# A change to a kernel

A Trainium2 kernel in Tile. Each change is traced through the code before it is run; then its result is given, and at the end why.

## The inputs

From the reference program:

~~~python
D_MODEL = 1024
BATCH = 1
SEQ = 1024
DEPTH = 2
PLE_DIM = 256
HEAD_DIM = 64
DA_HEADS = 4
DA_V = 2 * HEAD_DIM
DA_QK = DA_HEADS * 2 * HEAD_DIM
DA_WIDTH = DA_HEADS * DA_V
MLA_HEADS = 8
MLA_NOPE = 64
MLA_ROPE = 32
MLA_V = 64
MLA_Q_RANK = 256
MLA_KV_RANK = 128
MLA_WIDTH = MLA_HEADS * MLA_V
SW_HEADS = 8
SW_KV_HEADS = 2
SW_GROUP = SW_HEADS // SW_KV_HEADS
SW_WINDOW = 128
SW_WIDTH = SW_HEADS * HEAD_DIM
N_BRANCHES = 3
REL_BUCKETS = 32
REL_MAX_DIST = 128
BIAS_HEADS = DA_HEADS + SW_HEADS
Q_BLOCK = 128
ROPE_THETA = 10000.0
EPS = 1e-6
NEG = -1e30
IN_SIZES = (DA_QK, DA_QK, DA_WIDTH, DA_WIDTH,
            MLA_Q_RANK, MLA_KV_RANK, MLA_ROPE, MLA_WIDTH,
            SW_HEADS * HEAD_DIM, SW_KV_HEADS * HEAD_DIM, SW_KV_HEADS * HEAD_DIM, SW_WIDTH,
            N_BRANCHES * D_MODEL)
IN_TOTAL = sum(IN_SIZES)
kernel_name = "hybrid_diffattn_mla_swa_gated_merge"
_drawn_inputs = setup_inputs
def setup_inputs(seed: int = 0) -> dict:
    key = jax.random.key(seed)
    ks = jax.random.split(key, 24)
    f32 = jnp.float32
    def nrm(k, shape, scale):
        return jax.random.normal(k, shape, f32) * scale
    def gain(k, shape):
        return 1.0 + 0.05 * jax.random.normal(k, shape, f32)
    start = jax.random.randint(ks[2], (BATCH, 1), 0, 4096, dtype=jnp.int32)
    positions = start + jnp.arange(SEQ, dtype=jnp.int32)[None, :]
    return {
        "x": nrm(ks[0], (BATCH, SEQ, D_MODEL), 1.0),
        "p": nrm(ks[1], (DEPTH, BATCH, SEQ, PLE_DIM), 1.0),
        "positions": positions,
        "rel_bias": nrm(ks[3], (REL_BUCKETS, BIAS_HEADS), 0.3),
        "norm_pre": gain(ks[4], (DEPTH, D_MODEL)),
        "norm_post": gain(ks[5], (DEPTH, D_MODEL)),
        "w_in": nrm(ks[6], (DEPTH, D_MODEL, IN_TOTAL), D_MODEL ** -0.5),
        "da_lambda": nrm(ks[7], (DEPTH, 4, HEAD_DIM), 0.1),
        "da_subln": gain(ks[8], (DEPTH, DA_V)),
        "mla_q_norm": gain(ks[9], (DEPTH, MLA_Q_RANK)),
        "mla_w_qb": nrm(ks[10], (DEPTH, MLA_Q_RANK, MLA_HEADS * (MLA_NOPE + MLA_ROPE)), MLA_Q_RANK ** -0.5),
        "mla_kv_norm": gain(ks[11], (DEPTH, MLA_KV_RANK)),
        "mla_w_kvb": nrm(ks[12], (DEPTH, MLA_KV_RANK, MLA_HEADS * (MLA_NOPE + MLA_V)), MLA_KV_RANK ** -0.5),
        "sw_sinks": nrm(ks[13], (DEPTH, SW_HEADS), 0.5),
        "w_br_a": nrm(ks[14], (DEPTH, DA_WIDTH, D_MODEL), DA_WIDTH ** -0.5),
        "w_br_b": nrm(ks[15], (DEPTH, MLA_WIDTH, D_MODEL), MLA_WIDTH ** -0.5),
        "w_br_c": nrm(ks[16], (DEPTH, SW_WIDTH, D_MODEL), SW_WIDTH ** -0.5),
        "w_out": nrm(ks[17], (DEPTH, D_MODEL, D_MODEL), D_MODEL ** -0.5),
        "w_ple_gate": nrm(ks[18], (DEPTH, D_MODEL, D_MODEL), D_MODEL ** -0.5),
        "w_ple_proj": nrm(ks[19], (DEPTH, PLE_DIM, D_MODEL), PLE_DIM ** -0.5),
    }
def setup_inputs(seed=0):
    import zlib
    import numpy as np
    out = dict(_drawn_inputs(seed))
    spreads = {}
    factors = {'mla_q_norm': 6.614, 'mla_kv_norm': 3.902, 'sw_sinks': 8.0}
    for name, (base, spread) in spreads.items():
        noise = np.random.default_rng([zlib.crc32(name.encode()), seed]).standard_normal(out[name].shape)
        drawn = base * np.exp(spread * noise) if base else spread * noise
        out[name] = __import__('jax').numpy.asarray(drawn.astype(out[name].dtype))
    for name, factor in factors.items():
        out[name] = (out[name] * factor).astype(out[name].dtype)
    return out
~~~

## The kernel

This version passes the check below. Parts that the changes do not touch are left out, as marked.

~~~python
import math
from contextlib import ExitStack
import numpy as np
import concourse.bacc as _bacc
import concourse.bass as bass
import concourse.tile as tile
from concourse import mybir
from concourse.bass_utils import run_bass_kernel_spmd
F32 = mybir.dt.float32
F32R = mybir.dt.float32r
I32 = mybir.dt.int32
AF = mybir.ActivationFunctionType
ALU = mybir.AluOpType
AX = mybir.AxisListType
P = 128
S = 1024
D = 1024
DEPTH = 2
KT = D // P
# ... lines 20 to 22 left out
FILL = (3, 2, 2, 1, 1, 5, 3)
BANKS = dict(mm=3, av=1, sc=2, tr=2)
OFF = dict(aq=0, ak=512, av=1024, az=1536, bq=2048, bkv=2304, bkr=2432, bz=2464,
# ... lines 26 to 47 left out
class Builder:
    def __init__(self, tc, ctx, io):
        self.tc, self.nc, self.ctx, self.io = tc, tc.nc, ctx, io
        self.n = 0
    def uid(self, s):
        self.n += 1
        return f"{s}_{self.n}"
# ... lines 55 to 57 left out
    def copy(self, eng, out, in_, scale=None):
# ... lines 59 to 70 left out
    def split(self, H, L, src, he="a", le="v", scale=None):
        nc = self.nc
        self.copy(he, H, src, scale)
        h = H.bitcast(F32)
        if scale is None:
            (nc.vector if le == "v" else nc.gpsimd).tensor_tensor(L, src, h, ALU.subtract)
        else:
            nc.vector.scalar_tensor_tensor(L, src, scale, h, ALU.mult, ALU.subtract)
    def keep(self, ins):
        return self.tc.keep_in_program_order(ins)
    def mm(self, ps, terms):
        n = len(terms)
        for i, (w, x) in enumerate(terms):
            self.nc.tensor.matmul(ps, w, x, start=i == 0, stop=i == n - 1)
    def setup(self):
        nc, io = self.nc, self.io
        cp = self.pool("const")
        self.cp = cp
        self.big = self.pool("big")
# ... lines 90 to 124 left out
        self.ps = self.pool("psum", space=bass.MemoryType.PSUM)
        self.dr = self.pool("dram", space=bass.MemoryType.DRAM)
        self.xT_d = self.dr.tile([D, S], F32, name="xT_d")
        self.o_d = {(l, b): self.dr.tile([512, S], F32, name=f"o_d{l}{b}")
                    for l in range(DEPTH) for b in "abc"}
        self.g_d = self.dr.tile([3 * D, S], F32, name="g_d")
        self.z_d = {(l, b): self.dr.tile([512, S], F32, name=f"z_d{l}{b}")
# ... lines 132 to 136 left out
        self.vecs = [{"pre": pre[l]} for l in range(DEPTH)]
    def setup_vecs(self):
        nc, io, cp = self.nc, self.io, self.cp
# ... lines 140 to 150 left out
    def setup_lambda(self, tp):
        nc, io = self.nc, self.io
        for l in range(DEPTH):
# ... lines 154 to 160 left out
            sm = tp.tile([P, 2], F32, tag="sm", name=f"sm{l}")
# ... lines 162 to 168 left out
            sub = self.cp.tile([P, 1], F32, name=f"sub{l}")
# ... lines 170 to 240 left out
    def load_raw(self, src, pool=None, bufs=2, tag="w"):
        kt, n = src.shape[0] // P, src.shape[1]
        raw = (pool or self.w).tile([P, kt, n], F32, tag=tag + "r", bufs=bufs, name=self.uid("wr"))
        self.nc.sync.dma_start(raw, src.rearrange("(k p) n -> p k n", p=P))
        return raw
    def load_w(self, src, arr=None, le="v", pool=None, bufs=2, tag="w"):
        pool = pool or self.w
        kt, n = src.shape[0] // P, src.shape[1]
        raw = self.W0.pop(0) if self.W0 else self.load_raw(src, pool, bufs, tag)
        if arr is not None:
            return arr(raw)
        H = pool.tile([P, kt, n], F32R, tag=tag + "H", bufs=bufs, name=self.uid("wH"))
        L = pool.tile([P, kt, n], F32R, tag=tag + "L", bufs=bufs, name=self.uid("wL"))
        with self.tc.high_priority():
            self.split(H, L, raw, he="a", le=le)
        return H, L
    def psum(self, tag):
        return self.ps.tile([P, 512], F32, tag=tag, bufs=BANKS[tag],
                            name=self.uid(tag))
# ... lines 260 to 270 left out
    def unit(self, W, kts, rhs, evac, c0=0, halves=(0, 1), m=P, tag="mm"):
        H, L = W
        for hf in halves:
            ps = self.psum(tag)
            yield from self.group(ps[:m], kts, lambda kt: (H[:, kt, c0:c0 + m], L[:, kt, c0:c0 + m]),
                                  lambda kt: rhs[hf][kt])
            with self.tc.high_priority():
                evac(hf, ps)
            yield
    def big_tiles(self):
        return [[tuple(self.big.tile([P, 512], F32R, tag="big", bufs=32, name=self.uid("big"))
                       for _ in range(2)) for kt in range(KT)] for hf in range(2)]
    def win(self, l, c, n=P):
        return self.io["w_in"][l][:, c:c + n]
# ... lines 285 to 292 left out
    def fill(self, n):
        while n > 0 and self.fillers:
            self.started = self.fillers[0]
            try:
                next(self.fillers[0])
                n -= 1
            except StopIteration:
                self.fillers.pop(0)
    def drain(self, *gens):
        if self.fillers and self.fillers[0] is self.started and self.started not in gens:
            gens = (self.started, *gens)
        for g in gens:
            for _ in g:
                pass
            if g in self.fillers:
                self.fillers.remove(g)
    @staticmethod
    def by_halves(*units):
        for hf in range(2):
            for u in units:
                for _ in range(5):
                    next(u)
        for u in units:
            next(u, None)
    def weave(self, gen, n):
        for _ in gen:
            self.fill(n)
    def sq_add(self, pool, st, src, eng="g"):
        nc = self.nc
        if st is None:
            acc = pool.tile([P, 512], F32, tag="acc", bufs=2, name=self.uid("acc"))
            nc.scalar.activation(acc, src, AF.Square)
            return acc
        sq = pool.tile([P, 512], F32, tag="sq", bufs=2, name=self.uid("sq"))
        nc.scalar.activation(sq, src, AF.Square)
        (nc.gpsimd if eng == "g" else nc.vector).tensor_tensor(st, st, sq, ALU.add)
        return st
    def rstd(self, pool, acc, n):
        nc = self.nc
        ps = self.psum("tr")
# ... lines 333 to 335 left out
        st = pool.tile([P, 4], F32, tag="rs", bufs=2, name=self.uid("rs"))
        nc.scalar.activation(st, ps[:, 0:4], AF.Sqrt, bias=self.eps, scale=1.0 / n)
        nc.vector.reciprocal(st, st)
        dg = pool.tile([P, 4, P], F32, tag="dg", bufs=1, name=self.uid("dg"))
        rs = self.psum("tr")
        for t in range(4):
            nc.vector.tensor_scalar(dg[:, t], self.ident, st[:, t:t + 1], None, ALU.mult)
# ... lines 343 to 345 left out
    def norm_split(self, pool, x, w, rs, H, L, he="a", le="v"):
# ... lines 347 to 349 left out
        self.split(H, L, m, he, le)
    def entry(self):
        nc = self.nc
        w = self.vecs[0]["pre"]
        self.hT = self.big_tiles()
        pl = self.pe
        for hf in range(2):
            xs = self.x0[hf * 4:hf * 4 + 4]
            for x in xs:
                sq = pl.tile([P, D], F32, tag="xsq", bufs=1, name=self.uid("xsq"))
                st = pl.tile([P, 2], F32, tag="xst", bufs=4, name=self.uid("xst"))
                nc.scalar.activation(sq, x, AF.Square, accum_out=st[:, 0:1])
                nc.scalar.activation(st[:, 0:1], st[:, 0:1], AF.Sqrt, bias=self.eps, scale=1.0 / D)
                nc.vector.reciprocal(st[:, 1:2], st[:, 0:1])
                nc.vector.tensor_scalar(x, x, st[:, 1:2], None, ALU.mult)
            for kt in range(KT):
                ps = self.psum("sc" if kt % 2 else "tr")
# ... lines 367 to 369 left out
                H, L = self.hT[hf][kt]
                wk = w[:, kt:kt + 1]
                nc.scalar.activation(H, ps, AF.Copy, scale=wk)
                nc.vector.scalar_tensor_tensor(L, ps, wk, H.bitcast(F32), ALU.mult, ALU.subtract)
    def z_unit(self, l, b, j):
        W = self.load_w(self.win(l, OFF[b + "z"] + j * P))
        def evac(hf, ps):
            st = self.zp.tile([P, 512], F32, tag="zs", bufs=2, name=self.uid("zs"))
            self.copy("a", st, ps)
            self.nc.sync.dma_start(
                self.z_d[l, b][j * P:(j + 1) * P, hf * 512:(hf + 1) * 512], st)
        yield from self.unit(W, KT, self.hT, evac)
    def g_unit(self, l, bi, j):
        W = self.load_w(self.win(l, OFF["g"] + bi * D + j * P))
        def evac(hf, ps):
            st = self.zp.tile([P, 512], F32, tag="zs", bufs=2, name=self.uid("zs"))
            self.copy("a", st, ps)
            r0 = bi * D + j * P
            self.nc.sync.dma_start(self.g_d[r0:r0 + P, hf * 512:(hf + 1) * 512], st)
        yield from self.unit(W, KT, self.hT, evac)
    def stack_q(self, pool, l, c, tiles):
        W = self.load_w(self.win(l, c))
        def evac(hf, ps):
            sl = slice(hf * 512, hf * 512 + 512)
            for m in range(2):
                self.split(tiles[m][0:64, sl], tiles[m][64:128, sl], ps[m * 64:m * 64 + 64], scale=0.125)
        yield from self.unit(W, KT, self.hT, evac)
    def stack_k(self, pool, l, c, tiles, swapped):
        W = self.load_w(self.win(l, c))
        def evac(hf, ps):
            sl = slice(hf * 512, hf * 512 + 512)
            for m in range(2):
                self.split(tiles[m][0:64, sl], tiles[m][64:128, sl], ps[m * 64:m * 64 + 64])
# ... lines 403 to 408 stand in the diff
            vT = pool.tile([P, 512], F32, tag="vT", bufs=1, name=self.uid("vT"))
            self.copy("a", vT, ps)
            tr = self.psum("tr")
            for t in range(4):
                self.nc.tensor.transpose(tr[:, t * P:(t + 1) * P], vT[:, t * P:(t + 1) * P], self.ident)
            put(hf, tr.rearrange("p (t d) -> p t d", t=4))
        yield from self.unit(W, KT, self.hT, evac)
    def put_rows(self, pool, l, b, R):
        n = R.shape[1]
        tr = self.psum("tr")
        self.nc.tensor.transpose(tr[:n, 0:P], R, self.ident)
        rt = self.zp.tile([n, P], F32, tag="rt", name=self.uid("rt"))
        self.nc.vector.tensor_copy(rt, tr[:n, 0:P])
        self.nc.sync.dma_start(self.r_d[l, b].rearrange("h (i p) -> (h i) p", p=P), rt)
    def wt_tiles(self, pool, bufs=2):
        return tuple(pool.tile([P, 512], F32R, tag=t, bufs=bufs, name=self.uid(t)) for t in ("wtH", "wtL"))
    def diag_tiles(self, pool):
        self.diag = [tuple(pool.tile([P, 512], F32R, name=self.uid("wd")) for _ in range(2))
                     for _ in range(2)]
# ... lines 428 to 430 left out
    def sw(self, l):
        nc = self.nc
        with ExitStack() as ctx:
            pl = self.pool("sw", ctx)
            sink = pl.tile([P, 8], F32, name=self.uid("sink"))
            nc.gpsimd.dma_start(sink, self.io["sw_sinks"][l:l + 1, :].to_broadcast([P, 8]))
            bias = pl.tile([P, 8, 256], F32, name=self.uid("swb"))
            nc.gpsimd.dma_start(bias, self.bias_ap(4, 8))
            pe = self.pool("swe", ctx, side="right")
            kA = [pe.tile([P, S], F32R, name=self.uid("kA")) for _ in range(2)]
            qs = [pe.tile([P, S], F32R, name=self.uid("q")) for _ in range(2)]
            kB = [pl.tile([P, S], F32R, name=self.uid("kB")) for _ in range(2)]
            qs += [pl.tile([P, S], F32R, name=self.uid("q")) for _ in range(6)]
            Vp = pl.tile([P, 2, 2, 4, P], F32R, name=self.uid("Vp"))
            self.sums = pl.tile([P, 8, 8], F32, name=self.uid("sums"))
            R = pl.tile([P, 8, 8], F32, name=self.uid("R"))
            def put(hf, tr):
                for g in range(2):
                    self.split(Vp[:, g, hf, :, 0:64], Vp[:, g, hf, :, 64:128],
                               tr[:, :, g * 64:(g + 1) * 64])
            self.by_halves(self.stack_k(pl, l, OFF["ck"], kA, kB),
                           self.stack_q(pl, l, OFF["cq"], qs[0:2]))
            self.drain(self.stack_q(pl, l, OFF["cq"] + P, qs[2:4]))
            self.drain(self.v_unit(pl, l, OFF["cv"], put))
            rest = self.later(self.stack_q(pl, l, OFF["cq"] + 2 * P, qs[4:6]),
                              self.stack_q(pl, l, OFF["cq"] + 3 * P, qs[6:8]), front=True)
            late = None
            for g in range(2):
                if g == 1:
                    self.drain(*rest)
# ... lines 461 to 464 left out
                for i in range(8):
                    t = self.sw_tile(l, pl, g, i, bias, sink, qs, kA[g], kB[g], Vp)
                    next(t)
                    self.fill(FILL[0])
                    if late:
                        next(late, None)
                    late = t
            self.fill(FILL[0])
            next(late, None)
            nc.vector.reciprocal(R, self.sums)
            self.put_rows(pl, l, "c", R.rearrange("p h i -> p (h i)"))
            self.fill(FILL[5])
    def sw_tile(self, l, pl, g, i, bias, sink, qs, kA, kB, Vp):
        nc = self.nc
        v = self.vecs[l]
        k0 = 0 if i else P
        w = 256 - k0
        nk = w // P
        pss, mx = [], pl.tile([P, 4], F32, tag="mx", bufs=4, name=self.uid("mx"))
        for c in range(2):
            ps = self.psum("sc").rearrange("p (h k) -> p h k", h=2)
            for hh in range(2):
                q = qs[g * 4 + c * 2 + hh][:, i * P:(i + 1) * P]
                sl = slice((i - 1) * P + k0, (i + 1) * P)
                self.mm(ps[:, hh, k0:], [(q, kA[:, sl]), (q, kB[:, sl])])
            h0 = g * 4 + c * 2
            nc.vector.tensor_tensor(ps[:, :, k0:], ps[:, :, k0:], bias[:, h0:h0 + 2, k0:], ALU.add)
            nc.vector.tensor_reduce(mx[:, 2 * c:2 * c + 2], ps[:, :, k0:], AX.X, ALU.max)
            pss.append(ps)
        sk = sink[:, g * 4:g * 4 + 4]
        st = pl.tile([P, 3, 4], F32, tag="st", bufs=4, name=self.uid("st"))
        nm, sm, es = st[:, 0], st[:, 1], st[:, 2]
        nc.vector.tensor_tensor(mx, mx, sk, ALU.max)
        nc.vector.tensor_scalar(nm, mx, -1.0, None, ALU.mult)
        nc.vector.tensor_tensor(es, sk, mx, ALU.subtract)
        nc.scalar.activation(es, es, AF.Exp)
        e = pl.tile([P, 4, 256], F32, tag="e", bufs=3, name=self.uid("e"))
        for h in range(4):
            nc.scalar.activation(e[:, h, k0:], pss[h // 2][:, h % 2, k0:], AF.Exp,
                                 bias=nm[:, h:h + 1], accum_out=sm[:, h:h + 1])
        nc.vector.tensor_tensor(self.sums[:, g * 4:g * 4 + 4, i], sm, es, ALU.add)
        yield
        terms = []
        for kk in range(nk):
            tr = self.psum("tr")
            for h in range(4):
                self.nc.tensor.transpose(tr[:, h * P:(h + 1) * P], e[:, h, k0 + kk * P:k0 + (kk + 1) * P],
                                    self.ident)
            H, L = self.wt_tiles(pl, 3)
            self.split(H, L, tr)
# ... lines 515 to 517 left out
        av = self.psum("sc" if i % 2 else "av")
        self.mm(av, terms)
        o = self.fold_halves(pl, av, 512)
        nc.sync.dma_start(
            self.o_d[l, "c"][g * 256:(g + 1) * 256, i * P:(i + 1) * P].rearrange("(h d) q -> d h q", d=64),
# ... lines 523 to 538 left out
    def rows(self, pl, n, terms, near, sums):
        nc = self.nc
        ch = self.chunks(n)
        st = pl.tile([P, 2], F32, tag="st", bufs=8, name=self.uid("st"))
        pss = []
        for c, (k0, w) in enumerate(ch):
            ps = self.psum("sc")
            self.mm(ps[:, :w], [(q, k[:, k0:k0 + w]) for q, k in terms])
            near(ps, k0, w)
            nc.vector.tensor_reduce(st[:, c:c + 1], ps[:, :w], AX.X, ALU.max, negate=len(ch) == 1)
            pss.append(ps)
        if len(ch) == 2:
            nc.vector.tensor_reduce(st[:, 0:1], st[:, 0:2], AX.X, ALU.max, negate=True)
        e = pl.tile([P, S], F32, tag="e", bufs=4, name=self.uid("e"))
        for c, (k0, w) in enumerate(ch):
# ... lines 554 to 559 stand in the diff
        av = self.av = self.psum("av")
        self.square_sums(av)
        def add(last):
            for i, (w, x) in enumerate(terms):
                self.nc.tensor.matmul(av[:, 0:256], w, x, start=self.first and not i,
                            stop=last and i == len(terms) - 1)
            self.first = self.first and not terms
            terms.clear()
        self.first = True
        for kp in range(b + 1):
            tr = self.psum("tr")
            if kp == b:
                self.diag.reverse()
            H, L = self.diag[0] if kp == b else self.wt_tiles(pl)
# ... lines 574 to 580 left out
            self.split(H[:, z:], L[:, z:], tr[:, z:])
# ... lines 582 to 585 left out
            yield
# ... lines 587 to 592 left out
                                      self.ones[:, 0:1], start=True, stop=True)
            self.nc.vector.tensor_copy(ms, ps[:, 256:258])
            self.squares = None
    def da(self, l):
        nc = self.nc
        v = self.vecs[l]
        with ExitStack() as ctx:
            pl = self.pool("da", ctx)
            bias = pl.tile([P, 4, 256], F32, name=self.uid("dab"))
            nc.sync.dma_start(bias, self.bias_ap(0, 4))
            heads = []
            self.diag_tiles(pl)
            s0 = pl.tile([P, 4, 8], F32, name=self.uid("s0"))
            ms = pl.tile([P, 4, 8], F32, name=self.uid("ms"))
# ... lines 607 to 623 stand in the diff
            late = iter(())
            for h in range(4):
                nxt = []
                for b in range(4):
                    late = self.da_block(l, pl, h, b, heads[h], bias, late)
                    if not b and h < 3:
                        nxt = self.later(*prep(h + 1), front=True)
                self.drain(*nxt)
            self.weave(late, FILL[1])
            self.square_sums(self.psum("av"))
            f = lambda t: t.rearrange("p h i -> p (h i)")
            s0, ms = f(s0), f(ms)
            nc.vector.reciprocal(s0, s0)
            nc.vector.tensor_tensor(ms, ms, s0, ALU.mult)
            nc.vector.tensor_tensor(ms, ms, s0, ALU.mult)
            nc.scalar.activation(ms, ms, AF.Sqrt, bias=self.eps, scale=1.0 / P)
            nc.vector.reciprocal(ms, ms)
            nc.vector.tensor_tensor(ms, ms, s0, ALU.mult)
            self.put_rows(pl, l, "a", ms)
            self.fill(FILL[6])
    def da_block(self, l, pl, h, b, t, bias, late):
        nc = self.nc
        nlam = self.vecs[l]["nlam"]
        ws = []
        for i in (2 * b, 2 * b + 1):
            n = (i + 1) * P
            es = []
            def near(ps, k0, w):
                a = max(n - 256, k0)
                if a < k0 + w:
# ... lines 654 to 666 stand in the diff
                nc.vector.tensor_tensor(s0, sm[:, 0:1], sm[:, 1:2], ALU.add)
                nc.vector.tensor_tensor(sm[:, 2:3], sm[:, 2:3], sm[:, 3:4], ALU.add)
            else:
                nc.gpsimd.tensor_copy(s0, sm[:, 0:1])
            nc.vector.reciprocal(sm[:, 4:5], sm[:, 2:3])
            nc.vector.scalar_tensor_tensor(sm[:, 5:6], sm[:, 4:5], nlam, s0, ALU.mult, ALU.mult)
            nc.vector.scalar_tensor_tensor(
                e0[:, :n], e1[:, :n], sm[:, 5:6], e0[:, :n], ALU.mult, ALU.add)
            ws.append(e0)
            next(late, None)
            self.fill(FILL[1])
        self.weave(late, FILL[2])
        def vterms(kt, H, L):
            return [(t["VH"][:, kt], H), (t["VH"][:, kt], L), (t["VL"][:, kt], H)]
        def rest():
            yield from self.weighted(pl, ws, b, vterms)
# ... lines 683 to 688 left out
            nc.sync.dma_start(self.o_d[l, "a"][h * P:(h + 1) * P, b * 256:(b + 1) * 256], o)
        return rest()
    def mla(self, l):
        nc, io = self.nc, self.io
        v = self.vecs[l]
        with ExitStack() as ctx:
            pl = self.pool("mla", ctx)
            kH = [pl.tile([P, S], F32R, name=self.uid("kH")) for _ in range(2)]
            kL = [pl.tile([P, S], F32R, name=self.uid("kL")) for _ in range(2)]
            cq = [[tuple(pl.tile([P, 512], F32R, name=self.uid("cq")) for _ in range(2))
                   for _ in range(2)] for _ in range(2)]
            ckv = [[tuple(pl.tile([P, 512], F32R, name=self.uid("ckv")) for _ in range(2))]
                   for _ in range(2)]
            tq = pl.tile([P, S], F32, name=self.uid("tq"))
# ... lines 703 to 706 left out
            with ExitStack() as c2:
                self.mla_entry(l, self.pool("mlan", c2), kH, kL, cq, ckv)
# ... lines 709 to 711 left out
            sums = pl.tile([P, 8, 8, 2], F32, name=self.uid("sums"))
            nc.gpsimd.memset(sums, 0.0)
            self.sums = sums
            def prep(h):
                def arr(raw):
                    H = self.w.tile([P, 2, P], F32R, tag="wH", bufs=2, name=self.uid("wH"))
                    L = self.w.tile([P, 2, P], F32R, tag="wL", bufs=2, name=self.uid("wL"))
                    with self.tc.high_priority():
                        for d0, s0, n in ((0, 0, 96), (96, 80, 16), (112, 64, 16)):
                            self.split(H[:, :, d0:d0 + n], L[:, :, d0:d0 + n], raw[:, :, s0:s0 + n])
                    return H, L
                W = self.load_w(io["mla_w_qb"][l][:, h * 96:(h + 1) * 96], arr)
                qH, qL = (pq.tile([P, S], F32R, tag=t, bufs=2, name=self.uid(t)) for t in ("qH", "qL"))
                def evac_q(hf, ps):
                    sl = slice(hf * 512, hf * 512 + 512)
                    m = pq.tile([P, 512], F32, tag="m", bufs=1, name=self.uid("m"))
                    nc.vector.tensor_tensor(m, ps, tq[:, sl], ALU.mult)
                    self.split(qH[:, sl], qL[:, sl], m)
                yield from self.unit(W, 2, cq, evac_q)
                heads.setdefault(h, {})["q"] = qH, qL
            def prep_kv(h):
                u = h % 2
                vp = pl.tile([P, 8, P], F32R, tag="vp", bufs=2, name=self.uid("vp"))
                def evac_kv(hf, ps):
                    sl = slice(hf * 512, hf * 512 + 512)
                    vT = pl.tile([P, 512], F32, tag="vT", name=self.uid("vT"))
                    self.copy("a", vT, ps)
                    self.split(kH[u][0:64, sl], kL[u][0:64, sl], vT[0:64], le="g")
                    tr = self.psum("tr")
# ... lines 741 to 743 left out
                    t4 = slice(hf * 4, hf * 4 + 4)
                    self.split(vp[:, t4, 0:64], vp[:, t4, 64:128],
                               tr[:, 0:256].rearrange("p (t d) -> p t d", t=4))
                W = self.load_w(io["mla_w_kvb"][l][:, h * P:(h + 1) * P])
                yield from self.unit(W, 1, ckv, evac_kv)
                heads.setdefault(h, {}).update(k=(kH[u], kL[u]), vp=vp)
            self.weave(prep(0), 2)
            self.weave(prep_kv(0), 2)
            late = iter(())
            for h in range(8):
                nxt = []
                for b in range(4):
                    late = self.mla_block(l, pl, h, b, late=late, **heads[h])
                    if b == 1 and h < 7:
                        nxt += self.later(prep(h + 1), front=True)
                    if b == 2 and h < 7:
                        nxt += self.later(prep_kv(h + 1), front=True)
                self.drain(*nxt)
            self.weave(late, FILL[3])
            R = pl.tile([P, 8, 8], F32, name=self.uid("R"))
            nc.vector.tensor_tensor(R, sums[:, :, :, 0], sums[:, :, :, 1], ALU.add)
            nc.vector.reciprocal(R, R)
            self.put_rows(pl, l, "b", R.rearrange("p h i -> p (h i)"))
    def mla_entry(self, l, p2, kH, kL, cq, ckv):
        nc = self.nc
        v = self.vecs[l]
        N = 416
        WH = p2.tile([P, KT, N], F32R, name=self.uid("WH"))
        WL = p2.tile([P, KT, N], F32R, name=self.uid("WL"))
        for c in range(4):
            sl = slice(2 * c, 2 * c + 2)
            raw = self.w.tile([P, 2, N], F32, tag="wr", bufs=2, name=self.uid("wr"))
            nc.sync.dma_start(
                raw, self.io["w_in"][l][c * 256:(c + 1) * 256, OFF["bq"]:OFF["bq"] + N]
                .rearrange("(k p) n -> p k n", p=P))
            self.split(WH[:, sl], WL[:, sl], raw)
        for hf in range(2):
            raws = []
            st = p2.tile([P, 2, 4], F32, tag="st", bufs=2, name=self.uid("st"))
            for t in range(4):
                ps = self.psum("mm")
                sl = slice(t * P, (t + 1) * P)
                self.weave(self.group(ps[:, :N], KT,
                                      lambda kt: tuple(x[:, sl] for x in self.hT[hf][kt]),
                                      lambda kt: (WH[:, kt], WL[:, kt])), 1)
                r = p2.tile([P, 512], F32, tag="raw", bufs=5, name=self.uid("raw"))
                nc.vector.tensor_copy(r[:, :N], ps[:, :N])
                sq = p2.tile([P, 256], F32, tag="sq", bufs=2, name=self.uid("sq"))
                nc.scalar.activation(sq, ps[:, 0:256], AF.Square, accum_out=st[:, 0, t:t + 1])
                nc.scalar.activation(sq[:, 0:P], ps[:, 256:384], AF.Square, accum_out=st[:, 1, t:t + 1])
# ... lines 794 to 803 left out
                raws.append(r)
            for a, n in ((0, 256.0), (1, 128.0)):
                nc.scalar.activation(st[:, a], st[:, a], AF.Sqrt, bias=self.eps, scale=1.0 / n)
            nc.vector.reciprocal(st, st)
            for t in range(4):
                for a, sl in ((0, slice(0, 256)), (1, slice(256, 384))):
                    nc.vector.tensor_scalar(raws[t][:, sl], raws[t][:, sl], st[:, a, t:t + 1], None, ALU.mult)
            for j in range(4):
                tr = self.psum("tr")
                for t in range(4):
                    self.nc.tensor.transpose(tr[:, t * P:(t + 1) * P], raws[t][:, j * P:(j + 1) * P], self.ident)
                if j < 3:
                    H, L = cq[hf][j] if j < 2 else ckv[hf][0]
                    w = v["qn"][:, j:j + 1] if j < 2 else v["kvn"]
                    nc.scalar.activation(H, tr, AF.Copy, scale=w)
                    nc.vector.scalar_tensor_tensor(L, tr, w, H.bitcast(F32), ALU.mult, ALU.subtract)
                else:
                    sl = slice(hf * 512, hf * 512 + 512)
                    for u in range(2):
                        self.split(kH[u][64:128, sl], kL[u][64:128, sl], tr[64:128])
    def mla_block(self, l, pl, h, b, q, k, vp, late):
        nc = self.nc
        ws = []
        for i in (2 * b, 2 * b + 1):
            n = (i + 1) * P
            def near(ps, k0, w):
                if k0 + w == n:
                    nc.vector.tensor_tensor(ps[:, w - P:w], ps[:, w - P:w], self.cmask, ALU.add)
            qH, qL = (x[:, i * P:(i + 1) * P] for x in q)
            ws.append(self.rows(pl, n, [(qH, k[0]), (qH, k[1]), (qL, k[0])], near,
                                self.sums[:, h, i]))
            next(late, None)
            self.fill(FILL[3])
        self.weave(late, FILL[4])
        def vterms(kt, H, L):
            return [(vp[:, kt], H), (vp[:, kt], L)]
        def rest():
            yield from self.weighted(pl, ws, b, vterms)
            o = self.fold_halves(pl, self.av, 256)
            nc.sync.dma_start(self.o_d[l, "b"][h * 64:(h + 1) * 64, b * 256:(b + 1) * 256], o)
# ... lines 844 to 904 stand in the diff
                            nc.vector.tensor_tensor(yy, ps, sh, ALU.mult)
                            return
                        nc.vector.tensor_tensor(sh, ps, sh, ALU.mult)
                        if b == "b":
                            nc.gpsimd.tensor_tensor(yy, sh, yy, ALU.add)
                        else:
                            nc.vector.tensor_tensor(yy, sh, yy, ALU.add)
# ... lines 912 to 949 stand in the diff
        with ExitStack() as ctx:
            pl = self.pool("tail", ctx)
            pT = [[tuple(pl.tile([P, 512], F32R, name=self.uid("pT")) for _ in range(2))
                   for _ in range(2)] for _ in range(2)]
            def load_p(hf):
                pt = pl.tile([P, 4, PLE], F32, tag="pt", name=self.uid("pt"))
                nc.sync.dma_start(
                    pt, io["p"][l, 0, hf * 512:(hf + 1) * 512, :].rearrange("(t p) d -> p t d", p=P))
                for kt in range(2):
                    tr = self.psum("tr")
                    for t in range(4):
                        self.nc.tensor.transpose(tr[:, t * P:(t + 1) * P], pt[:, t, kt * P:(kt + 1) * P],
                                            self.ident)
                    self.split(*pT[hf][kt], tr)
            xn = [[pl.tile([P, 512], F32, name=self.uid("xn")) for _ in range(KT)] for _ in range(2)]
# ... lines 965 to 967 left out
            for hf in range(2):
                acc, xs = None, []
                if not l:
                    for t in range(4):
                        x = px.tile([P, D], F32, tag="x", bufs=4, name=self.uid("x"))
                        r0 = (hf * 4 + t) * P
                        nc.sync.dma_start(x, io["x"][0, r0:r0 + P, :])
                        xs.append(x)
                for j in range(KT):
                    W = self.load_w(io["w_out"][l][:, j * P:(j + 1) * P], le="v")
                    def evac(h_, ps):
                        nonlocal acc
                        nc.vector.tensor_copy(xn[hf][j], ps)
                        acc = self.sq_add(pl, acc, ps, "v" if j == KT - 1 else "g")
                    self.drain(self.unit(W, KT, self.yT, evac, halves=(hf,)))
                    if j == KT - 1:
                        load_p(hf)
                rs = self.rstd(pl, acc, D)
                for j in range(KT):
# ... lines 987 to 990 left out
                    else:
                        xo = self.psum("tr")
# ... lines 993 to 998 left out
                    self.split(*xnT[hf][j], x, le="g")
            c2.close()
            last = l == DEPTH - 1
            if not last:
                self.hT = self.big_tiles()
            done = ()
            def put_out(hf, j):
                for t in range(4):
                    tr = self.psum("tr")
# ... lines 1008 to 1013 left out
                    nc.sync.dma_start(io["out"][r0:r0 + P, j * P:(j + 4) * P], ot)
                    yield
            for hf in range(2):
                acc = None
                for j in range(KT):
                    if j % 4 == 0:
                        Wp = self.load_w(io["w_ple_proj"][l][:, j * P:(j + 4) * P], pool=pl, tag="p", bufs=1)
                    W = self.load_w(io["w_ple_gate"][l][:, j * P:(j + 1) * P], le="v")
                    x = xn[hf][j]
                    sg = pl.tile([P, 512], F32, tag="sg", bufs=2, name=self.uid("sg"))
                    def evac_p(h_, ps):
                        self.pp = ps
                    def evac_g(h_, ps):
                        nc.scalar.activation(sg, ps, AF.Sigmoid)
                    self.drain(self.unit(W, KT, xnT, evac_g, halves=(hf,)))
                    for _ in done:
                        pass
                    self.drain(self.unit(Wp, 2, pT, evac_p, c0=(j % 4) * P, halves=(hf,), tag="sc"))
                    end = j == KT - 1
                    nc.vector.tensor_tensor(sg, sg, self.pp, ALU.mult)
                    (nc.vector if end else nc.gpsimd).tensor_tensor(x, x, sg, ALU.add)
# ... lines 1035 to 1046 left out
    def build(self):
        self.setup()
        self.fillers, self.started, self.squares = [], None, None
# ... lines 1050 to 1053 left out
        for l in range(DEPTH):
# ... lines 1055 to 1059 left out
            if self.fillers:
                self.drain(self.fillers[0])
            self.drain(*zs)
# ... lines 1063 to 1070 left out
def kernel(**inputs):
# ... lines 1072 to 1074 left out
    io = {n: nc.dram_tensor(n, a.shape, mybir.dt.from_np(a.dtype), kind="ExternalInput").ap()
          for n, a in arrays.items()}
    io["out"] = nc.dram_tensor("out_0_dram", (S, D), F32, kind="ExternalOutput").ap()
# ... lines 1078 to 1081 left out
~~~

## The check

Each version is built for the chip and then run in the instruction-level simulator with its race detector on. The run must end, and the outputs must be finite and agree with the reference within bounds. A version can fail by a data race, a semaphore race, a deadlock, NaN or inf, wrong values, a read of memory that it has not written, or a refusal by the build. The simulator fills memory that was never written with NaN and refuses most reads of bytes that still belong to an earlier tile. Tile gives a tile its slot at its first write; tiles of one tag take their slots in the order in which the code first writes them, while other ready work may be reordered; a deadlock over slots is found when the kernel is built. The race detector takes semaphore waits and drains, with what follows from them, as order. Queue order serves between TensorE's matmuls and transposes, except in the row-tile case below; on another engine it does not order a compute instruction's write after an earlier compute instruction's read, whatever the distance. It also counts as data races, when nothing orders them, two engines on one PSUM bank and 32-partition quadrant, reads included; two matmuls from different row tiles of one tiling mode into one bank and quadrant; and two Pool instructions in which different Q7 cores both read or both write the same 16 partitions, the cores being counted from each operand's start partition. A wait on an engine's compute instruction covers its earlier compute instructions. Most reads of SBUF or PSUM bytes last written under another tensor's name are refused, padding included.

## Change 1, to the kernel above

~~~diff
--- before.py
+++ after.py
@@ -403,6 +403,23 @@
                 self.nc.sync.dma_start(swapped[m][0:64, sl].bitcast(F32), tiles[m][64:128, sl].bitcast(F32))
                 self.nc.sync.dma_start(swapped[m][64:128, sl].bitcast(F32), tiles[m][0:64, sl].bitcast(F32))
         yield from self.unit(W, KT, self.hT, evac)
+    def rows_q(self, pool, l, c, tiles):
+        W = self.load_w(self.win(l, c))
+        def evac(hf, ps):
+            sl = slice(hf * 512, hf * 512 + 512)
+            for m in range(2):
+                a, b = slice(m * 64, m * 64 + 64), slice(64 - m * 64, 128 - m * 64)
+                self.split(tiles[m][a, sl], tiles[m][b, sl], ps[a], scale=0.125)
+        yield from self.unit(W, KT, self.hT, evac)
+    def rows_k(self, pool, l, c, tiles, low):
+        W = self.load_w(self.win(l, c))
+        def evac(hf, ps):
+            sl = slice(hf * 512, hf * 512 + 512)
+            for m in range(2):
+                a, b = slice(m * 64, m * 64 + 64), slice(64 - m * 64, 128 - m * 64)
+                self.split(tiles[m][a, sl], low[a, sl], ps[a])
+                self.nc.sync.dma_start(tiles[m][b, sl].bitcast(F32), tiles[m][a, sl].bitcast(F32))
+        yield from self.unit(W, KT, self.hT, evac)
     def v_unit(self, pool, l, c, put):
         W = self.load_w(self.win(l, c))
         def evac(hf, ps):
@@ -554,6 +571,44 @@
             nc.scalar.activation(e[:, k0:k0 + w], pss[c][:, :w], AF.Exp, bias=st[:, 0:1],
                                  accum_out=sums[:, c:c + 1])
         return e
+    def two(self, pss, qs, ks, low, at=(0, 1)):
+        nc = self.nc
+        for ps, q, k in zip(pss, qs, ks):
+            nc.tensor.matmul(ps, q, k, start=True, stop=False)
+        for ps, q, m in zip(pss, qs, at):
+            a = slice(m * 64, m * 64 + 64)
+            nc.tensor.matmul(ps, q[a], low[a], start=False, stop=True)
+    def two_rows(self, pl, n, qs, kA, kL, near, sums):
+        nc = self.nc
+        ch = [(0, n)]
+        if n > 512:
+            b = max(n - 512, 256)
+            ch = [(0, n - b), (n - b, b)]
+        w = ch[0][1]
+        pss = [[self.psum("sc")] for _ in range(2)]
+        sts = [pl.tile([P, 2], F32, tag="st", bufs=8, name=self.uid("st")) for _ in range(2)]
+        self.two([p[0][:, :w] for p in pss], qs, [x[:, :w] for x in kA], kL[:, :w])
+        for m in range(2):
+            near(pss[m][0], 0, w)
+            nc.vector.tensor_reduce(sts[m][:, 0:1], pss[m][0][:, :w], AX.X, ALU.max, negate=len(ch) == 1)
+        for m in range(2):
+            st = sts[m]
+            if len(ch) == 2:
+                k0, w1 = ch[1]
+                ps = self.psum("sc")
+                a = slice(m * 64, m * 64 + 64)
+                self.mm(ps[:, :w1], [(qs[m], kA[m][:, k0:n]), (qs[m][a], kL[a, k0:n])])
+                near(ps, k0, w1)
+                nc.vector.tensor_reduce(st[:, 1:2], ps[:, :w1], AX.X, ALU.max)
+                nc.vector.tensor_reduce(st[:, 0:1], st[:, 0:2], AX.X, ALU.max, negate=True)
+                pss[m].append(ps)
+            e = pl.tile([P, S], F32, tag="e", bufs=4, name=self.uid("e"))
+            for c, (k0, w) in enumerate(ch):
+                nc.scalar.activation(e[:, k0:k0 + w], pss[m][c][:, :w], AF.Exp, bias=st[:, 0:1],
+                                     accum_out=sums[m][:, c:c + 1])
+            pss[m], ps, out = None, None, [e]
+            del e
+            yield out.pop()
     def weighted(self, pl, ws, b, vterms):
         nc = self.nc
         terms = []
@@ -607,17 +662,18 @@
             self.s0, self.ms = s0, ms
             def prep(h):
                 t = {}
-                for nm in ("q", "kA", "kB"):
+                for nm in ("q", "kA"):
                     t[nm] = [pl.tile([P, S], F32R, tag=f"{nm}{m}", bufs=2, name=self.uid(nm))
                              for m in range(2)]
+                t["kL"] = pl.tile([P, S], F32R, tag="kL", bufs=2, name=self.uid("kL"))
                 for nm in ("VH", "VL"):
                     t[nm] = pl.tile([P, 8, P], F32R, tag=nm, bufs=2, name=self.uid(nm))
                 def put(hf, tr):
                     sl = slice(hf * 4, hf * 4 + 4)
                     self.split(t["VH"][:, sl], t["VL"][:, sl], tr)
                 heads.append(t)
-                return (self.stack_k(pl, l, OFF["ak"] + h * P, t["kA"], t["kB"]),
-                        self.stack_q(pl, l, OFF["aq"] + h * P, t["q"]),
+                return (self.rows_k(pl, l, OFF["ak"] + h * P, t["kA"], t["kL"]),
+                        self.rows_q(pl, l, OFF["aq"] + h * P, t["q"]),
                         self.v_unit(pl, l, OFF["av"] + h * P, put))
             for g in prep(0):
                 self.weave(g, 1)
@@ -654,13 +710,13 @@
                     nc.vector.tensor_tensor(ps[:, a - k0:w], ps[:, a - k0:w],
                                             bias[:, h, a - n + 256:k0 + w - n + 256], ALU.add)
             sm = pl.tile([P, 6], F32, tag="sm", bufs=4, name=self.uid("sm"))
-            for m in range(2):
-                q = t["q"][m][:, i * P:(i + 1) * P]
-                es.append(self.rows(pl, n, [(q, t["kA"][m]), (q, t["kB"][m])], near,
-                                    sm[:, 2 * m:2 * m + 2]))
-                if not m:
-                    next(late, None)
-                    self.fill(FILL[2])
+            two = self.two_rows(pl, n, [x[:, i * P:(i + 1) * P] for x in t["q"]], t["kA"], t["kL"],
+                                near, [sm[:, 0:2], sm[:, 2:4]])
+            es.append(next(two))
+            next(late, None)
+            self.fill(FILL[2])
+            es.append(next(two))
+            two.close()
             e0, e1 = es
             s0 = self.s0[:, h, i:i + 1]
             if n > 512:
@@ -844,61 +900,31 @@
         return rest()
     def merge(self, l):
         nc, io = self.nc, self.io
+        v = self.vecs[l]
         with ExitStack() as ctx:
             pl = self.pool("merge", ctx)
             y = [[pl.tile([P, 512], F32, name=self.uid("y")) for _ in range(KT)] for _ in range(2)]
-            og, begun = {}, []
-            order = [(b, hf, j) for b in "abc" for hf in range(2) for j in range(4)]
-            blocks = [(b, j) for b in "abc" for j in range(0, KT, 2)]
-            def tiles(b):
+            while self.fillers:
+                self.drain(self.fillers[0])
+            for bi, b in enumerate("abc"):
                 if b == "b":
-                    og[b] = [[tuple(self.big.tile([P, 512], F32R, tag="big", bufs=32, name=self.uid("og"))
-                                    for _ in range(2)) for _ in range(4)] for _ in range(2)]
+                    og = [[tuple(self.big.tile([P, 512], F32R, tag="big", bufs=32, name=self.uid("og"))
+                                 for _ in range(2)) for _ in range(4)] for _ in range(2)]
                 else:
-                    og[b] = [[tuple(pl.tile([P, 512], F32R, tag=t, bufs=8, name=self.uid(t))
-                                    for t in ("oH", "oL")) for _ in range(4)] for _ in range(2)]
-            def begin():
-                if order:
-                    begun.append(self.gated(l, pl, *order.pop(0), og, tiles))
-                    next(begun[-1])
-            def finish(n):
-                for _ in range(n):
-                    if begun:
-                        for _ in begun.pop(0):
-                            pass
-                    begin()
-            def load():
-                if blocks:
-                    b, j = blocks.pop(0)
-                    return self.load_raw(io["w_br_" + b][l][:, j * P:(j + 2) * P])
-            def split(raw):
-                if raw is None:
-                    return
-                W = tuple(self.w.tile([P, 4, 256], F32R, tag=t, bufs=2, name=self.uid(t)) for t in ("wH", "wL"))
-                with self.tc.high_priority():
-                    self.split(*W, raw)
-                return W
-            finish(2)
-            n = len(self.fillers)
-            for k in range(n):
-                finish(8 * (k + 1) // n - 8 * k // n)
-                if k == n - 1:
-                    next(self.fillers[0])
-                    raw = load()
-                self.drain(self.fillers[0])
-            W = split(raw)
-            for bi, b in enumerate("abc"):
+                    og = [[tuple(pl.tile([P, 512], F32R, tag=t, bufs=8, name=self.uid(t))
+                                 for t in ("oH", "oL")) for _ in range(4)] for _ in range(2)]
+                for hf in range(2):
+                    for j in range(4):
+                        self.gated(l, pl, b, hf, j, og[hf][j])
                 if b == "c":
                     self.yT = self.big_tiles()
                 for j in range(KT):
+                    if j % 2 == 0:
+                        W = self.load_w(io["w_br_" + b][l][:, j * P:(j + 2) * P])
                     r0 = bi * D + j * P
                     s = pl.tile([P, S], F32, tag="sig", bufs=4, name=self.uid("sig"))
                     nc.sync.dma_start(s, self.g_d[r0:r0 + P, :])
                     nc.scalar.activation(s, s, AF.Sigmoid)
-                    if j % 2 == 0:
-                        raw = load()
-                    else:
-                        nxt = split(raw)
                     def evac(hf, ps):
                         yy, sh = y[hf][j], s[:, hf * 512:(hf + 1) * 512]
                         if b == "a":
@@ -912,38 +938,29 @@
                             self.split(*self.yT[hf][j], yy)
                     for hf in range(2):
                         tag = ("mm", "sc", "mm", "tr", "mm", "sc", "tr")[(16 * bi + 2 * j + hf) % 7]
-                        self.drain(self.unit(W, 4, og[b], evac, c0=(j % 2) * P, halves=(hf,), tag=tag))
-                    if j % 2:
-                        W = nxt
-                    finish((2, 1, 1, 1, 1, 1, 1, 0)[j])
-    def gated(self, l, pl, b, hf, j, og, tiles):
+                        self.drain(self.unit(W, 4, og, evac, c0=(j % 2) * P, halves=(hf,), tag=tag))
+    def gated(self, l, pl, b, hf, j, out):
         nc = self.nc
         src = (slice(j * P, (j + 1) * P), slice(hf * 512, (hf + 1) * 512))
-        o, z, rb, sg = (pl.tile([P, 512], F32, tag=t, bufs=3, name=self.uid(t))
-                        for t in ("o", "z", "rb", "sg"))
+        o = pl.tile([P, 512], F32, tag="o", bufs=3, name=self.uid("o"))
+        z = pl.tile([P, 512], F32, tag="z", bufs=3, name=self.uid("z"))
+        nc.sync.dma_start(o, self.o_d[l, b][src])
+        nc.sync.dma_start(z, self.z_d[l, b][src])
+        rb = pl.tile([P, 512], F32, tag="rb", bufs=3, name=self.uid("rb"))
         rd, ns = self.r_d[l, b], 1 if b == "a" else 2
-        nc.sync.dma_start(o, self.o_d[l, b][src])
         for a in range(ns):
             nc.sync.dma_start(
                 rb[a * P // ns:(a + 1) * P // ns],
                 rd[j * ns + a:j * ns + a + 1, src[1]].to_broadcast([P // ns, 512]))
-        nc.sync.dma_start(z, self.z_d[l, b][src])
+        sg = pl.tile([P, 512], F32, tag="sg", bufs=3, name=self.uid("sg"))
         nc.scalar.activation(sg, z, AF.Sigmoid)
-        if b != "c":
-            nc.gpsimd.tensor_tensor(z, sg, z, ALU.mult)
-        if b != "a":
+        nc.gpsimd.tensor_tensor(sg, sg, z, ALU.mult)
+        if b == "a":
+            nc.vector.scalar_tensor_tensor(o, o, self.vecs[l]["sub"], rb, ALU.mult, ALU.mult)
+        else:
             nc.gpsimd.tensor_tensor(o, o, rb, ALU.mult)
-        yield
-        if b not in og:
-            tiles(b)
-        if b == "a":
-            self.keep(nc.vector.scalar_tensor_tensor(o, o, self.vecs[l]["sub"], rb, ALU.mult, ALU.mult))
-            nc.vector.tensor_tensor(o, o, z, ALU.mult)
-        else:
-            self.keep(nc.vector.tensor_tensor(o, o, z, ALU.mult))
-            if b == "c":
-                nc.vector.tensor_tensor(o, o, sg, ALU.mult)
-        self.split(*og[b][hf][j], o)
+        nc.vector.tensor_tensor(o, o, sg, ALU.mult)
+        self.split(*out, o)
     def tail(self, l):
         nc, io = self.nc, self.io
         v = self.vecs[l]
~~~

### Trace

1. Hunks in order.
 - `rows_q`, `rows_k`: new evacuations of mm-tagged PSUM into `q`, `kA` and `kL` tiles, with two DMAs per half.
 - `two`, `two_rows`: new score code. It touches PSUM tag `sc`, SBUF tags `st` (8 slots) and `e` (4 slots), and `sm` columns 0:4.
 - `prep`: tags `kB0` and `kB1` go, tag `kL` [128,1024] with 2 slots comes.
 - `da_block`: the two `self.rows` calls become two `next(two)`.
 - `merge`: the pipelined `begin`/`finish`/`load`/`split` become straight loops. Tags `big`, `oH`, `oL`, `wr`, `wH`, `wL`, `sig` are used.
 - `gated`: from generator to plain function, with tags `o`, `z`, `rb`, `sg` at 3 slots. `keep` calls go.

2. `rows_q` operands. For m=0, a=0:64 and b=64:128; for m=1, a=64:128 and b=0:64. `self.split(tiles[m][a, sl], tiles[m][b, sl], ps[a], scale=0.125)` writes H at a, then L at b from `ps[a]` and H at a. Both inputs start on the same partition, and only one input is PSUM. So q[m] carries the high part at a and the low part at b. The operands are legal.

3. `rows_k`. H goes to `tiles[m][a]`, L to `low[a]`, and the DMA copies H into `tiles[m][b]`. m=0 fills `low[0:64]` and m=1 fills `low[64:128]`, so both halves of `kL` are written for both column halves before use. The DMA has SBUF on both sides and equal [64,512] shapes, and Tile orders it after the H write.

4. Arithmetic. The full matmul of q[m] with kA[m] gives (qH+qL)·kH over 128 rows. The second, with `q[a]` and `low[a]`, gives qH·kL. The older form also had qL·kL, a product of two rounding residues, which is far below the other terms. No wrong value is visible here.

5. Row tiles in `two`. Do the K=64 matmuls share a bank? `q[0:64]` goes to pss[0] and `q[64:128]` to pss[1]. These are separate PSUM tiles, and two live tiles never share a bank. Within one bank there is a full-array matmul and one 64-row tile only. The Trainium skill's rule about row tiles concerns different row tiles of one bank, and each map here has its own. The first matmul has `start=True`, the second `start=False`, so the has_written bits are cleared once per bank. This closes on `pss = [[self.psum("sc")] for _ in range(2)]`.

6. First trips of `two_rows`. At b=0, i=0, n=128 and ch=[(0,128)]; two `sc` tiles are written. `st[:,0:1]` gets the negated max, and each Exp reads its bank. For m=0 the `len(ch) == 2` branch is skipped, so the tile's last reader is its Exp and the slot returns. Blocks b=0 and b=1 give n=128 to 512, one chunk each. Here two slots suffice.

7. Middle trip: b=2, i=4, n=640. b in `two_rows` is max(128,256)=256, so ch=[(0,384),(384,256)]. Bias bookkeeping: in chunk 0 `near` has a=max(384,0)=384, not below 384, so it adds nothing. In chunk 1 a=384 and columns 0:256 of `bias` are added. That is right. At n=1024, b=512 and both chunks are 512 wide, one bank each.

8. Slots on that trip. `BANKS = dict(mm=3, av=1, sc=2, tr=2)` sums to 8 banks, and no hunk alters it; `psum` passes `bufs=BANKS[tag]`. `self.two` writes tile A (map 0, chunk 0) and tile B (map 1, chunk 0), so both `sc` slots are taken. In the loop, m=0 reaches `ps = self.psum("sc")` and `self.mm(ps[:, :w1], ...)`: tile C, a third tile of the tag, first written while A and B are held.

9. Can A or B be released before C is written?
 - A's last reader is `nc.scalar.activation(e[:, k0:k0 + w], pss[m][c][:, :w], AF.Exp, bias=st[:, 0:1], ...)` for c=0. Its bias is produced by the reduction of `st[:, 0:2]`, and `st[:, 1:2]` is the max over tile C. So A's release needs C's contents.
 - B's last reader is map 1's Exp, whose bias needs the max over tile D, that map's second chunk. D is a fourth `sc` tile, first written after C in the same tag.
 - C needs a slot from A or B; A needs C; B needs D, which comes after C.
 The cycle is closed with no third party able to break it.

10. Does anything free a slot by another route? `pss[m], ps, out = None, None, [e]` drops names only after map m's Exp instructions, and for m=0 it runs after C. The negated max of chunk 0 is not a copy of the bank. The fillers between the two `next` calls run after C was requested. Other users of `sc`, such as `sw_tile`, only add demand. The removed `self.rows` kept two `sc` tiles for one map, released them at that map's Exp, and only then began the other map, so two slots were enough. The new order raises the peak to three.

11. Is the path certain to be traced? `da` loops `for b in range(4)` for every head; b=2 and b=3 give n of 640, 768, 896 and 1024. Nothing guards it on data, so it is met while building.

12. `da_block` ordering. `sm[:, 0:2]` and `sm[:, 2:4]` match the old slices. For n≤512 only columns 0 and 2 are read by the printed else branch and the reciprocal. `e` has 4 slots as before.

13. `merge`. `while self.fillers: self.drain(self.fillers[0])` ends every hT reader before branch b's first `big` write. That branch takes 16 of 32 `big` slots; `yT` asks for 32 in branch c, after all branch b matmuls were traced, so the reused slots have readers that finish independently. `oH`/`oL` of branch c reuse branch a's 8 slots after its matmuls.

14. `load_w` on a 512×256 slice gives [128,4,256] tiles, the old shape. `gated` multiplies in place on `sg` and `o`, all SBUF, with Pool touching no PSUM; Tile orders across engines. The reuse of partition ranges between its Pool instructions keeps start partition 0 for all operands. Per partition, `kL` adds 8 KiB where the kB tags took 16 KiB, so space shrinks.

15. Forecast. The merge and row-layout parts look sound. The score code asks for a third `sc` bank while the two existing ones wait on its result, on every schedule from i=4 onward. The build should report a slot deadlock before any run.

Verdict before the run: it deadlocks (chance of passing: 3 in 100).

### Result

The version deadlocked.

~~~text
DeadlockException: Deadlock detected!
Tile sc_477_2638 (needed by I-2639, InstMatmult from kernel.py::84) is waiting for a slot of tag 'sc' of pool 'psum_15' (bufs=2); all of that tag's slots are held by sc_473_2628, sc_474_2629.
Tile vT_537_2991 (needed by I-2992, InstTensorCopy from kernel.py::62) is waiting for a slot of tag 'vT' of pool 'da_370' (bufs=1); all of that tag's slots are held by vT_534_2957.
Tile kA_574_3163 (needed by I-3271, InstTensorCopy from kernel.py::62) is waiting for a slot of tag 'kA0' of pool 'da_370' (bufs=2); all of that tag's slots are held by kA_380_2022, kA_444_2506.
Tile mm_629_3404 (needed by I-3405, InstMatmult from kernel.py::268) is waiting for a slot of tag 'mm' of pool 'psum_15' (bufs=3); all of that tag's slots are held by mm_536_2966, mm_594_3225, mm_602_3277.
Tile wH_681_3699 (needed by I-3701, InstTensorCopy from kernel.py::62) is waiting for a slot of tag 'wH' of pool 'w_3' (bufs=2); all of that tag's slots are held by wH_627_3400, wH_662_3597.
Tile wr_757_4067 (needed by I-4068, InstDMACopy from kernel.py::244) is waiting for a slot of tag 'wr' of pool 'w_3' (bufs=2); all of that tag's slots are held by wr_680_3697, wr_722_3888.
If the tiles on a line above must be live at the same time, raise bufs= for their tag or give some of them another tag.
  line 1095, in kernel: with tile.TileContext(nc) as tc:
~~~

## Trying a fix

Steps 8 to 10 found this fault. `sc_473` and `sc_474` are the two first chunks, and `sc_477`, needed by I-2639 in `mm`, is map 0's second chunk. With `bufs=2`, a repair must give each second chunk a bank outside `sc`. Tag `tr` suits: its printed users evacuate before yielding.

~~~diff
--- before.py
+++ after.py
@@ -596,5 +596,5 @@
             if len(ch) == 2:
                 k0, w1 = ch[1]
-                ps = self.psum("sc")
+                ps = self.psum("tr")
                 a = slice(m * 64, m * 64 + 64)
                 self.mm(ps[:, :w1], [(qs[m], kA[m][:, k0:n]), (qs[m][a], kL[a, k0:n])])
~~~

Map 0's second chunk now waits for no `sc` slot, so its Exps release the first `sc` tile and the `tr` tile; map 1 then does the same. The total stays at 8 banks, and one `tr` slot remains for transposes. What remains is a hidden fault: a full-array matmul followed by a 64-row one in the same bank, or a left-out line that holds `tr` longer. Passing is likelier than not. Chance of passing: 77 in 100.

The patched version passed the check.

The run confirms that the second chunks in `tr` end the slot deadlock with `BANKS` unchanged. The patch cures the fault and keeps the paired chunk-0 matmuls, but the second chunks now share two slots with the transposes. "its printed users evacuate before yielding" is false of `merge`, whose `unit` yields inside `group` before `evac`; it drains each unit at once. "a repair must give each second chunk a bank outside `sc`" is too strict: once map 0's second chunk is elsewhere, map 0's Exps free an `sc` slot that map 1's second chunk could take, and scoring one map at a time, as before the change, also breaks the cycle. "one `tr` slot remains for transposes" is not assured either: map 1's second chunk may take a `tr` slot before map 0's is released, though neither release waits for the other. The patched version was not run on a chip.

## Why change 1 failed

The deciding rule, from the code and the message: a tag with two slots cannot hold three tiles that must be live together. Before the change, `rows` needed at most two `sc` tiles for one map, and that map's Exps released them without waiting for the other map. The patched version takes the second chunk from another tag, so `sc` carries only the two chunk-0 tiles of `two_rows`. That removes the cycle itself and silences no check.

On a chip. The build stops while the instructions are being ordered, so no program exists and nothing reaches a chip.

The trace in hindsight. Steps 8 and 9 decided it and hold.

Step 13 has an unsupported part: "ends every hT reader before branch b's first `big` write". The printed `while self.fillers` loop drains only what stands in `self.fillers`; that every hT reader is there rests on left-out lines.

Step 10's account of the removed calls holds. Its phrase "The negated max of chunk 0" is false on this path: with two chunks `negate=len(ch) == 1` is false, so chunk 0's maximum is not negated; the verdict does not depend on it. The deadlock said nothing about the row tiles of step 5; the patched version keeps those lines and passed.

To carry over. When a change interleaves computations that each keep tiles of one tag until a later result is known, count the tiles of the tag that must be live together at the largest size and compare with its `bufs`, following each tile's last reader back to what it waits for.
